# A change to a kernel

A Trainium2 kernel in raw Bass. Each change is traced through the code before it is run; then its result is given, and at the end why.

## The inputs

From the reference program:

~~~python
D_MODEL = 1024
BATCH = 1
SEQ = 1024
DEPTH = 2
DEC_BATCH = 1
DEC_SEQ = 32
PAST_LEN = 128
CHUNK = 64
N_META = 16
MIX_W = D_MODEL
ATTN_W = MIX_W // 2
LRU_W = MIX_W - ATTN_W
V_DIM = 64
N_HEADS = ATTN_W // V_DIM
QK_NOPE = 64
QK_ROPE = 32
Q_LORA = 768
KV_LORA = 256
LRU_BLOCKS = 8
LRU_BW = LRU_W // LRU_BLOCKS
LRU_C = 8.0
CONV_W = 4
D_FF = 4 * D_MODEL
ROPE_THETA = 10000.0
Q_BLOCK = 128
EPS = 1e-6
SM_SCALE = (QK_NOPE + QK_ROPE) ** -0.5
IN_SPLITS = (Q_LORA, Q_LORA + KV_LORA, Q_LORA + KV_LORA + QK_ROPE, Q_LORA + KV_LORA + QK_ROPE + LRU_W)
IN_W = Q_LORA + KV_LORA + QK_ROPE + 2 * LRU_W
kernel_name = "hybrid_streaming_mla_rglru_step"
_drawn_inputs = setup_inputs
def setup_inputs(seed: int = 0) -> dict:
    key = jax.random.key(seed)
    ks = jax.random.split(key, 27)
    f32 = jnp.float32
    def nrm(k, shape, scale):
        return jax.random.normal(k, shape, f32) * scale
    def gain(k, shape):
        return 1.0 + 0.02 * jax.random.normal(k, shape, f32)
    u = jax.random.uniform(ks[19], (DEPTH, LRU_W), f32, 0.9, 0.999)
    return {
        "x_prompt": nrm(ks[0], (BATCH, SEQ, D_MODEL), 1.0),
        "x_sample": nrm(ks[1], (DEC_BATCH, DEC_SEQ, D_MODEL), 1.0),
        "cache_ckv": nrm(ks[2], (DEPTH, DEC_BATCH, PAST_LEN, KV_LORA), 1.0),
        "cache_kpe": nrm(ks[3], (DEPTH, DEC_BATCH, PAST_LEN, QK_ROPE), 1.0),
        "state_lru_h": nrm(ks[4], (DEPTH, DEC_BATCH, LRU_W), 0.5),
        "state_conv": nrm(ks[5], (DEPTH, DEC_BATCH, CONV_W - 1, LRU_W), 1.0),
        "meta_tokens": nrm(ks[6], (N_META, D_MODEL), 1.0),
        "norm_mix_g": gain(ks[7], (DEPTH, D_MODEL)),
        "w_in": nrm(ks[8], (DEPTH, D_MODEL, IN_W), D_MODEL ** -0.5),
        "q_norm_g": gain(ks[9], (DEPTH, Q_LORA)),
        "w_uq": nrm(ks[10], (DEPTH, Q_LORA, N_HEADS * (QK_NOPE + QK_ROPE)), Q_LORA ** -0.5),
        "kv_norm_g": gain(ks[11], (DEPTH, KV_LORA)),
        "w_ukv": nrm(ks[12], (DEPTH, KV_LORA, N_HEADS * (QK_NOPE + V_DIM)), KV_LORA ** -0.5),
        "conv_w": nrm(ks[13], (DEPTH, CONV_W, LRU_W), CONV_W ** -0.5),
        "conv_b": nrm(ks[14], (DEPTH, LRU_W), 0.02),
        "w_gate_a": nrm(ks[15], (DEPTH, LRU_BLOCKS, LRU_BW, LRU_BW), LRU_BW ** -0.5),
        "b_gate_a": nrm(ks[16], (DEPTH, LRU_W), 0.02),
        "w_gate_x": nrm(ks[17], (DEPTH, LRU_BLOCKS, LRU_BW, LRU_BW), LRU_BW ** -0.5),
        "b_gate_x": nrm(ks[18], (DEPTH, LRU_W), 0.02),
        "lru_lambda": jnp.log(u) - jnp.log1p(-u),
        "attn_out_g": gain(ks[20], (DEPTH, ATTN_W)),
        "lru_out_g": gain(ks[21], (DEPTH, LRU_W)),
        "w_out": nrm(ks[22], (DEPTH, MIX_W, D_MODEL), MIX_W ** -0.5),
        "norm_mlp_g": gain(ks[23], (DEPTH, D_MODEL)),
        "w_up": nrm(ks[24], (DEPTH, D_MODEL, D_FF), D_MODEL ** -0.5),
        "w_down": nrm(ks[25], (DEPTH, D_FF, D_MODEL), D_FF ** -0.5),
        "final_norm_g": gain(ks[26], (D_MODEL,)),
    }
def setup_inputs(seed=0):
    import zlib
    import numpy as np
    out = dict(_drawn_inputs(seed))
    spreads = {}
    factors = {'q_norm_g': 4.24,
     'b_gate_a': 8.0,
     'b_gate_x': 5.473,
     'attn_out_g': 11.875,
     'lru_out_g': 11.527,
     'norm_mlp_g': 2.893,
     'final_norm_g': 7.96}
    for name, (base, spread) in spreads.items():
        noise = np.random.default_rng([zlib.crc32(name.encode()), seed]).standard_normal(out[name].shape)
        drawn = base * np.exp(spread * noise) if base else spread * noise
        out[name] = __import__('jax').numpy.asarray(drawn.astype(out[name].dtype))
    for name, factor in factors.items():
        out[name] = (out[name] * factor).astype(out[name].dtype)
    return out
~~~

## The kernel

This version passes the check below. Parts that the changes do not touch are left out, as marked.

~~~python
from contextlib import ExitStack
import numpy as np
import concourse.bass as bass
from concourse import mybir
F32 = mybir.dt.float32
F32R = mybir.dt.float32r
ALU = mybir.AluOpType
ACT = mybir.ActivationFunctionType
AX_X = mybir.AxisListType.X
P = 128
DM, SEQ, DEPTH, DEC, PAST = 1024, 1024, 2, 32, 128
NMETA, QL, KVL, ROPE, NOPE, NH, LRU, ATT, CW, DFF = 16, 768, 256, 32, 64, 8, 512, 512, 4, 4096
VD = 64
EPS = 1e-6
SM_SCALE = float((NOPE + ROPE) ** -0.5)
STREAM = NMETA + SEQ
TOK = STREAM + DEC
T = TOK + 2
CH = T // 3
KW = 1296
KCH = KW // 3
PAST_A, META2, PAST_B, KEY_END = TOK, TOK + 96, TOK + 96 + NMETA, TOK + 96 + NMETA + 32
GELU_C = float(np.sqrt(2.0 / np.pi))
B_XR, B_GR, B_CKV, B_KR = [0, 1, 2, 3], [5, 6, 8, 9], [11, 12], 14
B_GATE = [4, 7, 10, 13]
B_CQ = [15, 16, 17, 18, 19, 20]
B_UQ, B_UV, B_UK = 21, 27, 28
B_OY, B_OO, B_MLP = 29, 34, 38
GROUPS, GT = 4, 8
NB = B_MLP + GROUPS * 2 * GT
U_SMIX = 0
U_XR, U_GATE, U_GR, U_CKV = [1, 2, 3, 4], [5, 9, 13, 17], [7, 8, 11, 12], [15, 16]
U_KR, U_SKV, U_SQ = 19, 21, 28
U_CQ = [20, 22, 23, 24, 25, 26]
U_UQ = [27, 29, 30, 31, 32, 33]
U_SY, U_V, U_K = 34, 35, 45
U_OY, U_SO, U_OO, U_SMLP, U_MLP = [49, 50, 51, 52, 54, 55, 56, 57], 53, 58, 66, 67
NU = U_MLP + GROUPS * 2 * GT
READ = {U_SMIX: ("root", 1), U_KR: ("kr_ev", 1), U_SKV: ("root", 2), U_SQ: ("root", 3), U_SY: ("root", 4), U_SO: ("root", 5), U_SMLP: ("root", 6)}
# ... lines 40 to 56 left out
LAST_UNIT = {}
# ... lines 58 to 68 left out
OY_TILES = [(0, 1), (2, 3), (4, 5), (6,), (7,)]
# ... lines 70 to 73 left out
WCOLS = {b: 1024 for b in range(NB)}
# ... lines 75 to 79 left out
V_GMIX, V_QG, V_KVG, V_CW, V_CB, V_BA, V_BX, V_LAM, V_AG, V_LG, V_MG, V_GNEXT = 0, 8, 14, 16, 32, 36, 40, 44, 48, 52, 56, 64
NVEC = 72
META_ROWS = NMETA
PAIRS = [(9, META2, META_ROWS, 0, 272, 0), (9, META2, META_ROWS, 272, 384, 0), (9, META2, META_ROWS, 656, 384, 0)]
for _t in range(8):
    _q = NMETA + 128 * _t
# ... lines 86 to 89 left out
SAMPLE_PAIRS = [(8, STREAM, P, STREAM, DEC, 0), (9, META2, NMETA + 32, STREAM, DEC, 0)]
_DIAG = sorted((x for x in PAIRS if x[5]), key=lambda x: {0: 0, 2: 1, 5: 2}.get(x[0], 3 + x[0]))
_REST = [x for x in PAIRS if not x[5]]
_REST = _REST[:-1] + SAMPLE_PAIRS[:1] + _REST[-1:] + SAMPLE_PAIRS[1:]
PAIRS = [y for x in zip(_REST, _DIAG) for y in x] + _REST[len(_DIAG):]
NP = len(PAIRS)
LAG = 3
MX_FROM = 3
MX_END = MX_FROM + 11
DVE_CHAIN = 82
VTILES = [NMETA + 128 * t for t in range(8)] + [STREAM, META2]
VW = 65 * NH
def o_place(q0):
    if q0 >= STREAM:
        return 5, 272 + q0 - STREAM
    if q0 < 272:
        return 5, q0
    return (6, q0 - 272) if q0 < 656 else (7, q0 - 656)
def group(q0):
    return 3 if q0 >= STREAM else 0 if q0 < 272 else 1 if q0 < 656 else 2
FIRST = [min(i for i, x in enumerate(PAIRS) if group(x[3]) == g) for g in range(4)]
LAST = [max(i for i, x in enumerate(PAIRS) if group(x[3]) == g) for g in range(4)]
MAXES = []
for _t in range(7):
    _n = NMETA + 128 * (_t + 1)
    _b = [(0, 0, max(256, min(_n, 512)))] + ([(1, 512 if _n - 512 > 64 else _n - 256, max(256, _n - 512))] if _n > 512 else [])
    if _t == 3:
        _r = [(0, P, 0, _n - 64, 0, 3), (64, P, 512 + 192, 64, 1, 3)]
    else:
        _r = [(0, P, 0, _n - 64, 0, _t), (64, P, _n - 64, 64, 1, _t)]
    MAXES.append((NMETA + 128 * _t, _b, _r))
MAXES.append((NMETA + 896, [(0, 0, 512), (1, 512, 464)], [(0, P, 0, 976, 0, 7)]))
MAXES.append((NMETA + 896, [(0, 784, 256)], [(64, P, 192, 64, 1, 7)]))
MAXES.append((0, [(0, 0, 256)], [(0, NMETA, 0, NMETA, 0, 8)]))
MAXES.append((TOK - P, [(0, STREAM, 256)], [(96, P, 0, KEY_END - STREAM, 0, 9)]))
NMX = len(MAXES)
BUF, P32_BEFORE, PH_BEFORE = [], [], []
for _g in range(NH * NP):
# ... lines 128 to 132 left out
def trunk(nc, xT, wst, vec, fgain, ropeC, ropeS, ident_in, past_ckv, past_kpe, h0, conv0,
          yT, ckv_out, kpe_out, h_out, conv_out, x_scr, sum_scr):
    ctx = ExitStack()
    with ctx:
        enter = ctx.enter_context
        TB, KB = T * 4, KW * 4
        total = 6 * 4096 + 8 * TB + 16 * TB + 8 * TB + 64 + 4 * TB + 2 * KB + KB + 2 * TB + TB
        base = -(-nc.sbuf_base // 32) * 32
        enter(nc.sbuf_tensor("arena", [P, (total + 64) // 4], F32))
# ... lines 142 to 147 left out
        def place(name, region, offset, cols, dt=F32):
            return nc.alloc_sbuf_tensor_at(name, [P, cols], dt, offset=regions[region] + offset, align_bytes=8)
        def tiles(name, region, first, n, dt=F32):
            return [place(f"{name}{i}", region, (first + i) * TB, T, dt) for i in range(n)]
        raw = [place(f"raw{i}", "W", i * 4096, 1024) for i in range(2)]
# ... lines 153 to 162 left out
        kpe = place("kpe", "KP", 0, KW)
# ... lines 164 to 171 left out
        qn, qr = tiles("qn", "X", 0, 4), tiles("qr", "X", 4, 2)
        rtmp = place("rtmp", "X", 6 * TB, T)
        kf = [place(f"kf{i}", "R", 8 * TB + i * KB, KW) for i in range(4)]
        ra = [place(f"ra{i}", "F", 20992 + i * TB, T) for i in range(3)] + [place("ra3", "R", 20992, T)]
# ... lines 176 to 179 left out
        ks = [[place("keh", "R", ke, KW, F32R), place("kel", "R", ke + KB, KW, F32R)],
              [place("koh", "CK", 0, KW, F32R), place("kol", "CK", KB, KW, F32R)]]
# ... lines 182 to 187 left out
        def p_buffers(g):
            n32, nh = BUF[g]
            return ((pd[n32], phd[nh]) if PAIRS[g % NP][5] else (pn[n32], phn[nh])) + (pl[g % 3],)
        rc = place("rc", "X", 4 * TB + 1536 * 8, T)
        srow = place("srow", "KP", 0, T)
# ... lines 193 to 201 left out
        def sb(name, shape, dt=F32):
            return enter(nc.sbuf_tensor(name, shape, dt))
# ... lines 204 to 218 left out
        ps = enter(nc.psum_tensor("ps", [P, 8, 512], F32))
        PER = {}
        def sem(name, per_layer=0):
            s = enter(nc.semaphore(name))
            PER[name] = per_layer
            S[name] = s
        S = {}
        for name, per in (
# ... lines 227 to 233 left out
            ("ckv_ev", 2), ("ckv_sq", 2), ("ckv_sum", 1), ("ckv_n", 2), ("ckv_hi", 2), ("ckv_lo", 2),
            ("kr_ev", 1), ("kpe_new", 1), ("kpe_meta", 1), ("kpe", 16 * 8), ("kpe_out", 16), ("kv_out", 32), ("ckv_full", 1), ("hid_out", 1), ("small_out", 32), ("g_poly", 4), ("spw_abs", 1), ("spw_exp", 1), ("sp2", 1),
            ("cq_ev", 6), ("cq_sq", 6), ("cq_sum", 5), ("cq_hi", 6), ("cq_lo", 6),
            ("qn", 4), ("qr_ev", 2), ("qr", 2), ("ra", 16 * 8),
            ("y_sq", 4), ("y_sum", 3), ("y_n", 4), ("v_one", 1), ("v_hi", 10), ("v_lo", 10), ("kf", 4),
            ("kslot_hi", 2), ("kslot_lo", 2),
            ("slot_const", 1), ("row_set", 12), ("q_hi", NH), ("q_lo", NH), ("s", NH * NP), ("p", NH * NP), ("p_lo", NH * NP),
            ("pv", NH * NP), ("mxmm", NH * NMX), ("mxred", NH * NMX), ("mxc", NH), ("mxt", NH), ("mt_hi", NH), ("mt_lo", NH),
            ("aug", 16 * 6 * NH), ("o_ev", NH), ("s_ev", NH), ("sum_out", 16 * NH), ("sum_in", 16 * 4), ("inv", 4), ("inv_out", 16 * 4),
            ("inv_in", 16 * NH), ("o", 4), ("o_sq", 4), ("o_sum", 3), ("o_n", 4), ("o_hi", 4), ("o_lo", 4),
            ("y_hi", 4), ("y_lo", 4), ("oy_ev", 8), ("xm_hi", 8), ("xm_lo", 8), ("xm_sq", 8), ("xm_sum", 7),
            ("relu", GROUPS * GT), ("f_sq", GROUPS * GT), ("f_hi", GROUPS * GT), ("f_lo", GROUPS * GT), ("res_add", 8 + GROUPS * 8),
# ... lines 246 to 249 left out
        def col(c):
            return vecs[:, c:c + 1]
        def chunks(tile):
            return tile[:, 0:T].rearrange("p (c n) -> p c n", c=3)
        def slot(u):
            return ps[:, 3 * (u % 2):3 * (u % 2) + 3, 0:CH]
        def half(e):
            return slice(64 * e, 64 * e + 64)
        def wait_alone(engine, name, value):
            value = engine.to_reg(value)
            engine.wait_ge(S["const_in"], 64)
            engine.wait_ge(S[name], value)
        PE_ROWS = [slice(64, 96), slice(0, 32)]
        SHIFT_ROW = [96, 32]
        MAX_ROWS, ALL_ROWS = [96, P], [97, P]
        @block.sync
        def _(sp):
# ... lines 267 to 271 left out
            with sp.Fori(0, DEPTH) as L:
                def w(name, k):
                    assert k > 0, name
                    sp.wait_ge(S[name], L * PER[name] + k)
                for n in (0, 1):
                    sp.wait_ge(S["w_lo"], L * NB + 1)
                    sp.dma_start(raw[n][:, :], wst[L * NB + n]).then_inc(S[f"raw{n}"], 16)
                sp.wait_ge(S["xg_hi"], L * 8 + 8)
                sp.wait_ge(S["xg_lo"], L * 8 + 8)
# ... lines 281 to 284 left out
                w("mm", U_SMIX + 1)
                sp.dma_start(cosT[:, :], ropeC).then_inc(S["table_in"], 16)
                sp.dma_start(sinT[:, :], ropeS).then_inc(S["table_in"], 16)
                with sp.Fori(1, 16) as i:
                    for n in (0, 1):
                        sp.wait_ge(S["w_lo"], L * NB + 2 * i + n)
                        sp.dma_start(raw[n][:, :], wst[L * NB + 2 * i + n]).then_inc(S[f"raw{n}"], 16)
                for h in range(NH):
                    if h in (0, 4):
                        w("qr", h // 4 + 1)
                    if h == 0:
                        w("y", 4)
                    src = qr[h // 4][32 * (h % 4):32 * (h % 4) + 32, :]
                    sp.dma_start(ra[h // 2][PE_ROWS[h % 2], :], src).then_inc(S["ra"], 16)
                for h in range(NH + 1):
                    if h < NH:
                        e = h % 2
                        r = slice(SHIFT_ROW[e], SHIFT_ROW[e] + 1)
                        w("mt_lo", h + 1)
                        for part, rows in ((0, mth), (1, mtl)):
                            q, m = qs[e][part][:, :].bitcast(F32), rows[:, :].bitcast(F32)
                            sp.dma_start(q[r, NMETA:STREAM].rearrange("a (t n) -> a t n", t=8), m[0:8, :]).then_inc(S["aug"], 16)
                            sp.dma_start(q[r, 0:NMETA], m[8:9, 0:NMETA]).then_inc(S["aug"], 16)
                            sp.dma_start(q[r, STREAM:TOK], m[9:10, P - DEC:P]).then_inc(S["aug"], 16)
                    if h >= 1:
                        k = h - 1
                        w("s_ev", k + 1)
                        sp.dma_start(sum_scr[k:k + 1, :], srow[64 * (k % 2):64 * (k % 2) + 1, 0:TOK]).then_inc(S["sum_out"], 16)
                        if k % 2 == 1:
                            j = k // 2
                            w("sum_out", 16 * (k + 1))
                            flat = sum_scr[2 * j:2 * j + 2, :].rearrange("a (r n) -> (a r) n", r=8)
                            sp.dma_start(comp[:, :], flat).then_inc(S["sum_in"], 16)
                            w("inv", j + 1)
                            sp.dma_start(flat, comp[:, :]).then_inc(S["inv_out"], 16)
                            w("inv_out", 16 * (j + 1))
                            for e in range(2):
# ... lines 322 to 326 left out
                with sp.Fori(16, NB // 2) as i:
                    for n in (0, 1):
                        sp.wait_ge(S["w_lo"], L * NB + 2 * i + n)
                        sp.dma_start(raw[n][:, :], wst[L * NB + 2 * i + n]).then_inc(S[f"raw{n}"], 16)
            for m in range(8):
                sp.wait_ge(S["yout"], m + 1)
# ... lines 333 to 335 left out
        def _(pe):
            PASSES = (("h", "h"), ("h", "l"), ("l", "h"))
            with pe.Fori(0, DEPTH) as L:
                def w(name, k):
                    assert k > 0, name
                    pe.wait_ge(S[name], L * PER[name] + k)
                def take(u):
                    if u >= 2:
                        w(*READ[u - 2])
# ... lines 345 to 357 left out
                def tok(tile):
                    return lambda q: tile[:, q * CH:(q + 1) * CH]
                def to_slot(u):
                    return lambda q: ps[:, 3 * (u % 2) + q, 0:CH]
                def norm_sum(u, tile):
                    take(u)
                    for q in range(3):
                        mm = nc.tensor.matmul(ps[:, 3 * (u % 2) + q, 0:CH], ones[:, :], tile[:, q * CH:(q + 1) * CH], start=True, stop=True)
                    mm.then_inc(S["mm"], 1)
# ... lines 367 to 369 left out
                XH, XL = [tok(t) for t in xgh], [tok(t) for t in xgl]
                pe.wait_ge(S["xg_lo"], L * 8 + 8)
                def gates(c):
                    w("xc_lo", c + 1)
                    for k in range(2):
                        product(to_slot(U_GATE[c] + k), U_GATE[c] + k, B_GATE[c], 128 * k, [tok(xch)], [tok(xcl)])
# ... lines 376 to 418 left out
                take(U_K + 5)
                def max_step(h, s):
                    e = h % 2
                    q0, banks, _ = MAXES[s]
                    rows = slice(0, MAX_ROWS[e])
                    if h or s:
                        w("mxred", h * NMX + s)
                    if s == 0:
                        w("q_hi", h + 1)
                        if h >= 1:
                            w("mxt", h)
                            w("mt_lo", h)
                    for bank, k0, n in banks:
                        mm = nc.tensor.matmul(ps[:, 3 + bank, 0:n], qs[e][0][rows, q0:q0 + P], ks[e][0][rows, k0:k0 + n], start=True, stop=True)
                    mm.then_inc(S["mxmm"], 1)
                def max_rows(h):
                    w("mxc", h + 1)
                    nc.tensor.transpose(ps[:, 3, 0:P], mx[:, :], ident[:, :]).then_inc(S["mxt"], 1)
                w("kslot_lo", 2)
                for s in range(NMX):
                    max_step(0, s)
                max_rows(0)
                for gi in range(NH * NP + LAG):
                    h, i = divmod(gi, NP)
                    e = h % 2
                    if h < NH:
# ... lines 445 to 460 left out
                    if gi >= LAG:
# ... lines 462 to 464 left out
                        bank, c0 = o_place(q0)
                        _, hi, lo = p_buffers(gk)
                        w("p_lo", gk + 1)
                        if k == 0 and hk >= 1:
                            w("o_ev", hk)
                            w("s_ev", hk)
                        v0 = VW * kt + 65 * hk
                        for j, (v, p) in enumerate(((vh, hi), (vl, hi), (vh, lo))):
                            mm = nc.tensor.matmul(ps[0:65, bank, c0:c0 + n], v[0:n_rows, v0:v0 + 65], p[0:n_rows, 0:n],
                                                  start=(k in FIRST and j == 0), stop=(k in LAST and j == 2))
                        mm.then_inc(S["pv"], 1)
                w("o_ev", NH)
                w("s_ev", NH)
                w("mxt", NH)
                w("mt_lo", NH)
                for bi, ms in enumerate(OY_TILES):
# ... lines 481 to 491 left out
                w("root", 6)
                wait_alone(pe, "res_add", L * PER["res_add"] + 8)
                w("xm_lo", 8)
                MH, ML = [tok(t) for t in xmh], [tok(t) for t in xml]
                FH, FL = [tok(t) for t in fh], [tok(t) for t in fl]
                with pe.Fori(0, GROUPS) as gg:
                    for k in range(2 * GT):
                        u, b = U_MLP + k, B_MLP + k
                        pe.wait_ge(S["w_lo"], L * NB + gg * (2 * GT) + (b + 2))
                        if k < 2:
                            pe.wait_ge(S["res_add"], L * PER["res_add"] + gg * 8 + (7 + k))
                        else:
                            name, j = ("relu", k - 1) if k < GT + 2 else ("res_add", 8 + k - 2 - GT + 1)
# ... lines 505 to 521 left out
        def _(act):
# ... lines 523 to 531 left out
            with act.Fori(0, DEPTH) as L:
                def w(name, k):
                    assert k > 0, name
                    act.wait_ge(S[name], L * PER[name] + k)
                def split(b):
                    w(f"raw{b % 2}", 16 * (b // 2 + 1))
                    if b >= 2:
                        w("mm", LAST_UNIT[b - 2] + 1)
                    n = WCOLS[b]
                    nc.scalar.activation(whi[b % 2][:, 0:n], raw[b % 2][:, 0:n], ACT.Copy).then_inc(S["w_hi"], 1)
                def root(u, dst, dim):
                    w("mm", u + 1)
                    nc.scalar.activation(chunks(dst), slot(u), ACT.Sqrt, scale=1.0 / dim, bias=eps[:, 0:1]).then_inc(S["root"], 1)
                def xc_hi(c):
                    w("conv", c + 1)
                    if c:
                        w("mm", U_GATE[c - 1] + 2)
                    nc.scalar.activation(xch[:, :], xc[c][:, :], ACT.Copy).then_inc(S["xc_hi"], 1)
# ... lines 550 to 562 left out
                def gelu_a(c):
                    w("gr_ev", c + 1)
                    w("lru_w", c + 1)
                    nc.scalar.activation(t2[:, :], g[c][:, :], ACT.Square).then_inc(S["g_sq"], 1)
                def gelu_b(c):
                    w("g_cube", c + 1)
                    nc.scalar.activation(t2[:, :], t2[:, :], ACT.Tanh, scale=GELU_C).then_inc(S["g_tanh"], 1)
# ... lines 570 to 612 left out
                def cq_square(c):
                    w("cq_ev", c + 1)
                    if c == 1:
                        w("ckv_n", 2)
                    if c >= 2:
                        w("cq_sum", c - 1)
                    nc.scalar.activation((sqt if c else sqa)[:, :], cq[c][:, :], ACT.Square).then_inc(S["cq_sq"], 1)
# ... lines 620 to 658 left out
                for j in range(4):
                    w("mm", U_K + j + 1)
                    b0 = 3 * ((U_K + j) % 2)
                    nc.scalar.activation(kf[j][:, :].rearrange("p (c n) -> p c n", c=3), ps[:, b0:b0 + 3, 0:KCH], ACT.Copy).then_inc(S["kf"], 1)
                split(29)
                split(30)
                w("kpe", 16 * 8)
                w("slot_const", 1)
                for e in range(2):
                    nc.scalar.activation(ks[e][0][PE_ROWS[e], :], kpe[PE_ROWS[e], :], ACT.Copy).then_inc(S["kslot_hi"], 1)
                def shift_hi(h):
                    w("mxt", h + 1)
                    if h:
                        w("aug", 16 * 6 * h)
                    nc.scalar.activation(mth[0:10, :], ps[0:10, 3, 0:P], ACT.Copy, scale=-1.0).then_inc(S["mt_hi"], 1)
                def o_out(h):
                    w("pv", (h + 1) * NP)
                    d, r = o[h // 2], half(h % 2)
                    nc.scalar.activation(d[r, 0:272], ps[0:64, 5, 0:272], ACT.Copy)
                    nc.scalar.activation(d[r, STREAM:TOK], ps[0:64, 5, 272:272 + DEC], ACT.Copy)
                    nc.scalar.activation(d[r, 272:STREAM].rearrange("p (a n) -> p a n", a=2), ps[0:64, 6:8, 0:384], ACT.Copy).then_inc(S["o_ev"], 1)
                shift_hi(0)
                w("row_set", 12)
# ... lines 682 to 759 left out
        def _(dve):
            V = nc.vector
# ... lines 762 to 769 left out
            with dve.Fori(0, DEPTH) as L:
                def w(name, k):
                    assert k > 0, name
                    dve.wait_ge(S[name], L * PER[name] + k)
                def link(ins):
                    chain[0] += 1
                    ins.then_inc(S["dve_chain"], 1)
                    w("dve_chain", chain[0])
                def split(b):
                    w("w_hi", b + 1)
                    n = WCOLS[b]
                    V.tensor_tensor(wlo[b % 2][:, 0:n], raw[b % 2][:, 0:n], whi[b % 2][:, 0:n].bitcast(F32), ALU.subtract).then_inc(S["w_lo"], 1)
                def rstd(dst, n):
                    w("root", n)
                    V.reciprocal(dst[:, :], dst[:, :]).then_inc(S["rstd"], 1)
                    w("rstd", n)
                def scaled(u, dst, by, name):
                    w("mm", u + 1)
                    V.tensor_tensor(chunks(dst), slot(u), chunks(by), ALU.mult).then_inc(S[name], 1)
                def lo(dst, src, hi, name, gain=None):
                    if gain is None:
                        V.tensor_tensor(dst, src, hi.bitcast(F32), ALU.subtract).then_inc(S[name], 1)
                    else:
                        V.scalar_tensor_tensor(out=dst, in0=src, scalar=gain, in1=hi.bitcast(F32), op0=ALU.mult, op1=ALU.subtract)\
                            .then_inc(S[name], 1)
# ... lines 795 to 808 left out
                def xc_lo(c):
                    w("xc_hi", c + 1)
                    lo(xcl[:, :], xc[c][:, :], xch[:, :], "xc_lo")
# ... lines 812 to 827 left out
                def gelu(c):
                    w("g_tanh", c + 1)
                    link(V.scalar_tensor_tensor(out=g[c][:, :], in0=t2[:, :], scalar=1.0, in1=g[c][:, :], op0=ALU.add, op1=ALU.mult))
                    V.scalar_tensor_tensor(out=g[c][:, :], in0=g[c][:, :], scalar=0.5, in1=xc[c][:, :], op0=ALU.mult, op1=ALU.mult)\
                        .then_inc(S["y"], 1)
                HALF_SWAP = list(range(16, 32)) + list(range(16))
                def rotate(buf, tmp, name):
                    link(V.stream_shuffle(tmp, buf, HALF_SWAP))
                    link(V.tensor_tensor(tmp, tmp, sinT[:, :], ALU.mult))
                    link(V.tensor_tensor(buf, buf, cosT[:, :], ALU.mult))
                    V.tensor_tensor(buf, buf, tmp, ALU.add).then_inc(S[name], 1)
# ... lines 839 to 948 left out
                scaled(U_UQ[4], qr[0], rs, "qr_ev")
                wait_alone(dve, "qr_ev", L * PER["qr_ev"] + 1)
                rotate(qr[0][:, :], rtmp[:, :], "qr")
                split(27)
                scaled(U_UQ[5], qr[1], rs, "qr_ev")
                wait_alone(dve, "qr_ev", L * PER["qr_ev"] + 2)
                w("qr", 1)
                rotate(qr[1][:, :], rtmp[:, :], "qr")
# ... lines 957 to 967 left out
                        .then_inc(S["v_lo"], 1)
                for c in range(4):
                    V.tensor_tensor(g[c][:, :], g[c][:, :], rs[:, :], ALU.mult).then_inc(S["y_n"], 1)
                split(29)
                split(30)
                w("kpe_out", 16)
                for e in range(2):
                    w("kslot_hi", e + 1)
                    lo(ks[e][1][PE_ROWS[e], :], kpe[PE_ROWS[e], :], ks[e][0][PE_ROWS[e], :], "kslot_lo")
                def slot_parts(h):
                    j, e = h // 2, h % 2
                    return (qs[e], qn[j], half(e)), (qs[e], ra[j], PE_ROWS[e]), (ks[e], kf[j], half(e))
                def load_hi(h):
                    if h == 0:
                        w("ra", 16 * NH)
                        w("qn", 4)
                        w("kf", 4)
                    if h >= 2:
                        w("s", (h - 1) * NP)
                    if h % 2 == 1 and h >= 3:
                        V.memset(qs[1][0][32:33, :].bitcast(F32), 0.0)
                    for dst, src, rows in slot_parts(h):
                        ins = V.tensor_copy(dst[0][rows, :], src[rows, :])
                    ins.then_inc(S["q_hi"], 1)
                def load_lo(h, part):
                    dst, src, rows = slot_parts(h)[part]
                    if part == 0:
                        w("q_hi", h + 1)
                    ins = V.tensor_tensor(dst[1][rows, :], src[rows, :], dst[0][rows, :].bitcast(F32), ALU.subtract)
                    if part == 2:
                        ins.then_inc(S["q_lo"], 1)
                def reduce_max(h, s):
                    w("mxmm", h * NMX + s + 1)
                    if s == 0 and h:
                        w("mxt", h)
                    for lo_, hi_, c0, n, second, c in MAXES[s][2]:
                        dst = (mx2 if second else mx)[lo_:hi_, c:c + 1]
                        ins = V.reduce_max(dst, ps[lo_:hi_, 3:5, :].rearrange("p a n -> p (a n)")[:, c0:c0 + n], AX_X)
                    ins.then_inc(S["mxred"], 1)
                def both_halves(h):
                    w("mxred", (h + 1) * NMX)
                    V.tensor_tensor(mx[64:P, 0:8], mx[64:P, 0:8], mx2[64:P, :], ALU.max).then_inc(S["mxc"], 1)
                def shift_lo(h):
                    w("mt_hi", h + 1)
                    V.scalar_tensor_tensor(out=mtl[0:10, :], in0=ps[0:10, 3, 0:P], scalar=-1.0, in1=mth[0:10, :].bitcast(F32),
                                           op0=ALU.mult, op1=ALU.subtract).then_inc(S["mt_lo"], 1)
                def sums_out(h):
                    w("pv", (h + 1) * NP)
                    if h >= 2:
                        w("sum_out", 16 * (h - 1))
                    r = slice(64 * (h % 2), 64 * (h % 2) + 1)
                    V.tensor_copy(srow[r, 0:272], ps[64:65, 5, 0:272])
                    V.tensor_copy(srow[r, STREAM:TOK], ps[64:65, 5, 272:272 + DEC])
                    V.tensor_copy(srow[r, 272:STREAM].rearrange("p (a n) -> p a n", a=2), ps[64:65, 6:8, 0:384]).then_inc(S["s_ev"], 1)
                def invert(j):
                    w("sum_in", 16 * (j + 1))
                    V.reciprocal(comp[:, :], comp[:, :]).then_inc(S["inv"], 1)
                def divide(j):
                    w("inv_in", 32 * (j + 1))
                    w("o_ev", 2 * j + 2)
                    V.memset(o[j][:, TOK:T], 0.0)
                    V.tensor_tensor(o[j][:, 0:TOK], o[j][:, 0:TOK], rc[:, 0:TOK], ALU.mult).then_inc(S["o"], 1)
                load_hi(0)
                for part in range(3):
                    load_lo(0, part)
                for s in range(NMX):
                    reduce_max(0, s)
                both_halves(0)
                shift_lo(0)
                for h in range(NH):
                    for i in range(NP):
                        if i == 0 and h + 1 < NH:
                            load_hi(h + 1)
# ... lines 1041 to 1061 left out
                def add_up(u, m, name):
                    w("mm", u + 1)
                    V.tensor_tensor(x[m].rearrange("p (c n) -> p c n", c=3), x[m].rearrange("p (c n) -> p c n", c=3), slot(u), ALU.add)\
                        .then_inc(S[name], 1)
# ... lines 1066 to 1099 left out
                            V.tensor_tensor(wlo[b % 2][:, :], raw[b % 2][:, :], whi[b % 2][:, :].bitcast(F32), ALU.subtract).then_inc(S["w_lo"], 1)
# ... lines 1101 to 1131 left out
        def _(pool):
            G = nc.gpsimd
            def save_x(m):
                pool.dma_start(x_scr[m], x[m]).then_inc(S["x_out"], 16)
# ... lines 1136 to 1143 left out
            with pool.Fori(0, DEPTH) as L:
                def w(name, k, alone=False):
                    assert k > 0, name
                    if alone:
                        wait_alone(pool, name, L * PER[name] + k)
                    else:
                        pool.wait_ge(S[name], L * PER[name] + k)
                def sum_squares(acc, tmp, n, sq, out):
                    for m in range(1, n):
                        w(sq, m + 1)
                        if m > 1:
                            w(out, m - 1)
                        G.tensor_tensor(acc, acc, tmp, ALU.add).then_inc(S[out], 1)
                def cube(c):
                    w("g_sq", c + 1, alone=True)
                    G.tensor_scalar(t2[:, :], t2[:, :], 0.044715, 1.0, ALU.mult, ALU.add).then_inc(S["g_poly"], 1)
                    w("g_poly", c + 1)
                    G.tensor_tensor(t2[:, :], t2[:, :], g[c][:, :], ALU.mult).then_inc(S["g_cube"], 1)
# ... lines 1162 to 1166 left out
                for q in range(4):
                    r = slice(32 * q, 32 * q + 32)
                    pool.dma_start(kpe[r, PAST_A:META2], past_kpe[L, :, 0:96]).then_inc(S["kpe"], 16)
                    pool.dma_start(kpe[r, PAST_B:KEY_END], past_kpe[L, :, 96:PAST]).then_inc(S["kpe"], 16)
                pool.dma_start(kpe_out[L], kpe[0:ROPE, 0:TOK]).then_inc(S["kpe_out"], 16)
                w("ckv_full", 1, alone=True)
                for c in range(2):
                    pool.dma_start(ckv_out[L, c], ckv[c][:, 0:TOK]).then_inc(S["kv_out"], 16)
                sum_squares(sqa[:, :], sqt[:, :], 6, "cq_sq", "cq_sum")
                w("hid_out", 1, alone=True)
                pool.dma_start(h_out[L], hbuf[:, :, :]).then_inc(S["small_out"], 16)
                pool.dma_start(conv_out[L], cbuf[:, :, :, :]).then_inc(S["small_out"], 16)
                sum_squares(t3[:, :], t4[:, 0:T], 4, "y_sq", "y_sum")
                w("kf", 4)
                w("qr", 2)
                w("ra", 16 * NH, alone=True)
                n_row = 0
                for k in range(2):
                    for dst, value in ((pd[k][:, 0:64], 0.0), (phd[k][:, 0:64].bitcast(F32), 0.0), (ks[0][k][96:97, :].bitcast(F32), 1.0 - k),
# ... lines 1186 to 1189 left out
                        w("row_set", n_row, alone=True)
                G.memset(ks[1][0][32:33, :].bitcast(F32), 1.0).then_inc(S["slot_const"], 1)
                w("slot_const", 1)
                for gi in range(NH * NP):
# ... lines 1194 to 1196 left out
                    if gi >= 3:
                        w("pv", gi - 2)
                    G.tensor_tensor(lo[0:rows, 0:n], whole[0:rows, 0:n], hi[0:rows, 0:n].bitcast(F32), ALU.subtract).then_inc(S["p_lo"], 1)
                sum_squares(osq[:, :], osqt[:, :], 4, "o_sq", "o_sum")
                sum_squares(msq[:, :], rs[:, :], 8, "xm_sq", "xm_sum")
# ... lines 1202 to 1213 left out
_OUTS = [("yT", (8, P, T)), ("ckv_out", (DEPTH, 2, P, TOK)), ("kpe_out", (DEPTH, ROPE, TOK)), ("h_out", (DEPTH, P, 4, 2)),
         ("conv_out", (DEPTH, P, 4, 2, CW - 1))]
def kernel(**inputs):
# ... lines 1217 to 1222 left out
    def block(w):
        k, m = w.shape
        return w.reshape(k // P, P, m).transpose(1, 0, 2).reshape(P, -1)
    wst = np.zeros((DEPTH * NB, P, 1024), f32)
    s0, s1, s2, s3 = QL, QL + KVL, QL + KVL + ROPE, QL + KVL + ROPE + LRU
    for l in range(DEPTH):
        def put(b, w):
            wst[l * NB + b, :, 0:w.shape[1]] = w
# ... lines 1231 to 1266 left out
    def cols(v):
        return v.reshape(-1, P).T
# ... lines 1269 to 1278 left out
    inv = (f32(10000.0) ** (-np.arange(0, ROPE, 2, dtype=f32) / f32(ROPE))).astype(f32)
    ang = inv[:, None] * pos[None, :]
    cos, sin = np.cos(ang).astype(f32), np.sin(ang).astype(f32)
    arrays["ropeC"] = np.tile(np.concatenate([cos, cos], 0), (4, 1))
    arrays["ropeS"] = np.tile(np.concatenate([-sin, sin], 0), (4, 1))
# ... lines 1284 to 1289 left out
    args = [nc.dram_tensor(f"in_{n}", v.shape, F32, kind="ExternalInput").ap() for n, v in arrays.items()]
    args += [nc.dram_tensor(f"out_{n}", s, F32, kind="ExternalOutput").ap() for n, s in _OUTS]
    args += [nc.dram_tensor("x_scratch", (8, P, T), F32, kind="Internal").ap(), nc.dram_tensor("sum_scratch", (NH, TOK), F32, kind="Internal").ap()]
    trunk(nc, *args)
    res = _run(nc, [{f"in_{n}": v for n, v in arrays.items()}], core_ids=[0]).results[0]
    yT, ckv, kpe, hs, cv = (res[f"out_{n}"] for n, _ in _OUTS)
    y = yT.reshape(DM, T).T
    ckv = ckv.reshape(DEPTH, KVL, TOK).transpose(0, 2, 1)
    kpe = kpe.transpose(0, 2, 1)
# ... lines 1299 to 1304 left out
~~~

## The check

Each version is built for the chip and then run in the instruction-level simulator with its race detector on. The run must end, and the outputs must be finite and agree with the reference within bounds. A version can fail by a data race, a semaphore race, a deadlock, NaN or inf, wrong values, a read of memory that it has not written, or a refusal by the build. The simulator fills memory that was never written with NaN and refuses most reads of bytes that still belong to an earlier tile. The race detector takes semaphore waits and drains, with what follows from them, as order. Queue order serves between TensorE's matmuls and transposes, except in the row-tile case below; on another engine it does not order a compute instruction's write after an earlier compute instruction's read, whatever the distance. It also counts as data races, when nothing orders them, two engines on one PSUM bank and 32-partition quadrant, reads included; two matmuls from different row tiles of one tiling mode into one bank and quadrant; and two Pool instructions in which different Q7 cores both read or both write the same 16 partitions, the cores being counted from each operand's start partition. A wait on an engine's compute instruction covers its earlier compute instructions. Most reads of SBUF or PSUM bytes last written under another tensor's name are refused, padding included.

## Change 1, to the kernel above

~~~diff
--- before.py
+++ after.py
@@ -95,7 +95,7 @@
 NP = len(PAIRS)
 LAG = 3
 MX_FROM = 3
-MX_END = MX_FROM + 11
+MX_END = MX_FROM + 8
 DVE_CHAIN = 82
 VTILES = [NMETA + 128 * t for t in range(8)] + [STREAM, META2]
 VW = 65 * NH
@@ -111,17 +111,22 @@
 LAST = [max(i for i, x in enumerate(PAIRS) if group(x[3]) == g) for g in range(4)]
 MAXES = []
 for _t in range(7):
-    _n = NMETA + 128 * (_t + 1)
-    _b = [(0, 0, max(256, min(_n, 512)))] + ([(1, 512 if _n - 512 > 64 else _n - 256, max(256, _n - 512))] if _n > 512 else [])
+    _q, _n = NMETA + 128 * _t, NMETA + 128 * (_t + 1)
+    _b = [(0, _q, 0, max(256, min(_n, 512)))]
+    if _n > 512:
+        _b.append((1, _q, 512 if _n - 512 > 64 else _n - 256, max(256, _n - 512)))
     if _t == 3:
         _r = [(0, P, 0, _n - 64, 0, 3), (64, P, 512 + 192, 64, 1, 3)]
     else:
         _r = [(0, P, 0, _n - 64, 0, _t), (64, P, _n - 64, 64, 1, _t)]
-    MAXES.append((NMETA + 128 * _t, _b, _r))
-MAXES.append((NMETA + 896, [(0, 0, 512), (1, 512, 464)], [(0, P, 0, 976, 0, 7)]))
-MAXES.append((NMETA + 896, [(0, 784, 256)], [(64, P, 192, 64, 1, 7)]))
-MAXES.append((0, [(0, 0, 256)], [(0, NMETA, 0, NMETA, 0, 8)]))
-MAXES.append((TOK - P, [(0, STREAM, 256)], [(96, P, 0, KEY_END - STREAM, 0, 9)]))
+    MAXES.append((_b, _r))
+MAXES.append(([(0, NMETA + 896, 0, 512), (1, NMETA + 896, 512, 464)], [(0, P, 0, 976, 0, 7)]))
+MAXES.append(([(0, NMETA + 896, 784, 256)], [(64, P, 192, 64, 1, 7)]))
+MAXES.append(([(0, 0, 0, 256)], [(0, NMETA, 0, NMETA, 0, 8)]))
+MAXES.append(([(0, TOK - P, STREAM, 256)], [(96, P, 0, KEY_END - STREAM, 0, 9)]))
+def _both(a, b):
+    return a[0] + [(1, *x[1:]) for x in b[0]], a[1] + [(lo, hi, 512 + c0, *rest) for lo, hi, c0, *rest in b[1]]
+MAXES = [_both(MAXES[0], MAXES[1]), _both(MAXES[2], MAXES[9]), *MAXES[3:8], _both(MAXES[8], MAXES[10])]
 NMX = len(MAXES)
 BUF, P32_BEFORE, PH_BEFORE = [], [], []
 for _g in range(NH * NP):
@@ -234,12 +239,12 @@
             ("ckv_ev", 2), ("ckv_sq", 2), ("ckv_sum", 1), ("ckv_n", 2), ("ckv_hi", 2), ("ckv_lo", 2),
             ("kr_ev", 1), ("kpe_new", 1), ("kpe_meta", 1), ("kpe", 16 * 8), ("kpe_out", 16), ("kv_out", 32), ("ckv_full", 1), ("hid_out", 1), ("small_out", 32), ("g_poly", 4), ("spw_abs", 1), ("spw_exp", 1), ("sp2", 1),
             ("cq_ev", 6), ("cq_sq", 6), ("cq_sum", 5), ("cq_hi", 6), ("cq_lo", 6),
-            ("qn", 4), ("qr_ev", 2), ("qr", 2), ("ra", 16 * 8),
+            ("qn", 4), ("qr_ev", 2), ("qr", 2), ("ra0", 16 * 4), ("ra1", 16 * 4),
             ("y_sq", 4), ("y_sum", 3), ("y_n", 4), ("v_one", 1), ("v_hi", 10), ("v_lo", 10), ("kf", 4),
             ("kslot_hi", 2), ("kslot_lo", 2),
             ("slot_const", 1), ("row_set", 12), ("q_hi", NH), ("q_lo", NH), ("s", NH * NP), ("p", NH * NP), ("p_lo", NH * NP),
             ("pv", NH * NP), ("mxmm", NH * NMX), ("mxred", NH * NMX), ("mxc", NH), ("mxt", NH), ("mt_hi", NH), ("mt_lo", NH),
-            ("aug", 16 * 6 * NH), ("o_ev", NH), ("s_ev", NH), ("sum_out", 16 * NH), ("sum_in", 16 * 4), ("inv", 4), ("inv_out", 16 * 4),
+            ("aug", 16 * 6 * NH), ("o_ev", 2 * NH), ("s_ev", 2 * NH), ("sum_out", 16 * NH), ("sum_in", 16 * 4), ("inv", 4), ("inv_out", 16 * 4),
             ("inv_in", 16 * NH), ("o", 4), ("o_sq", 4), ("o_sum", 3), ("o_n", 4), ("o_hi", 4), ("o_lo", 4),
             ("y_hi", 4), ("y_lo", 4), ("oy_ev", 8), ("xm_hi", 8), ("xm_lo", 8), ("xm_sq", 8), ("xm_sum", 7),
             ("relu", GROUPS * GT), ("f_sq", GROUPS * GT), ("f_hi", GROUPS * GT), ("f_lo", GROUPS * GT), ("res_add", 8 + GROUPS * 8),
@@ -295,7 +300,7 @@
                     if h == 0:
                         w("y", 4)
                     src = qr[h // 4][32 * (h % 4):32 * (h % 4) + 32, :]
-                    sp.dma_start(ra[h // 2][PE_ROWS[h % 2], :], src).then_inc(S["ra"], 16)
+                    sp.dma_start(ra[h // 2][PE_ROWS[h % 2], :], src).then_inc(S[f"ra{h // 4}"], 16)
                 for h in range(NH + 1):
                     if h < NH:
                         e = h % 2
@@ -308,7 +313,7 @@
                             sp.dma_start(q[r, STREAM:TOK], m[9:10, P - DEC:P]).then_inc(S["aug"], 16)
                     if h >= 1:
                         k = h - 1
-                        w("s_ev", k + 1)
+                        w("s_ev", 2 * (k + 1))
                         sp.dma_start(sum_scr[k:k + 1, :], srow[64 * (k % 2):64 * (k % 2) + 1, 0:TOK]).then_inc(S["sum_out"], 16)
                         if k % 2 == 1:
                             j = k // 2
@@ -419,7 +424,6 @@
                 take(U_K + 5)
                 def max_step(h, s):
                     e = h % 2
-                    q0, banks, _ = MAXES[s]
                     rows = slice(0, MAX_ROWS[e])
                     if h or s:
                         w("mxred", h * NMX + s)
@@ -428,16 +432,18 @@
                         if h >= 1:
                             w("mxt", h)
                             w("mt_lo", h)
-                    for bank, k0, n in banks:
+                    for bank, q0, k0, n in MAXES[s][0]:
                         mm = nc.tensor.matmul(ps[:, 3 + bank, 0:n], qs[e][0][rows, q0:q0 + P], ks[e][0][rows, k0:k0 + n], start=True, stop=True)
                     mm.then_inc(S["mxmm"], 1)
                 def max_rows(h):
                     w("mxc", h + 1)
                     nc.tensor.transpose(ps[:, 3, 0:P], mx[:, :], ident[:, :]).then_inc(S["mxt"], 1)
-                w("kslot_lo", 2)
+                w("kslot_hi", 1)
                 for s in range(NMX):
                     max_step(0, s)
                 max_rows(0)
+                w("slot_const", 1)
+                w("kslot_lo", 2)
                 for gi in range(NH * NP + LAG):
                     h, i = divmod(gi, NP)
                     e = h % 2
@@ -465,16 +471,16 @@
                         bank, c0 = o_place(q0)
                         _, hi, lo = p_buffers(gk)
                         w("p_lo", gk + 1)
-                        if k == 0 and hk >= 1:
-                            w("o_ev", hk)
-                            w("s_ev", hk)
+                        if k in (0, 2) and hk >= 1:
+                            w("o_ev", 2 * hk - 1 + k // 2)
+                            w("s_ev", 2 * hk - 1 + k // 2)
                         v0 = VW * kt + 65 * hk
                         for j, (v, p) in enumerate(((vh, hi), (vl, hi), (vh, lo))):
                             mm = nc.tensor.matmul(ps[0:65, bank, c0:c0 + n], v[0:n_rows, v0:v0 + 65], p[0:n_rows, 0:n],
                                                   start=(k in FIRST and j == 0), stop=(k in LAST and j == 2))
                         mm.then_inc(S["pv"], 1)
-                w("o_ev", NH)
-                w("s_ev", NH)
+                w("o_ev", 2 * NH)
+                w("s_ev", 2 * NH)
                 w("mxt", NH)
                 w("mt_lo", NH)
                 for bi, ms in enumerate(OY_TILES):
@@ -660,12 +666,11 @@
                     w("mm", U_K + j + 1)
                     b0 = 3 * ((U_K + j) % 2)
                     nc.scalar.activation(kf[j][:, :].rearrange("p (c n) -> p c n", c=3), ps[:, b0:b0 + 3, 0:KCH], ACT.Copy).then_inc(S["kf"], 1)
+                w("kpe", 16 * 8)
+                for e in range(2):
+                    nc.scalar.activation(ks[e][0][PE_ROWS[e], :], kpe[PE_ROWS[e], :], ACT.Copy).then_inc(S["kslot_hi"], 1)
                 split(29)
                 split(30)
-                w("kpe", 16 * 8)
-                w("slot_const", 1)
-                for e in range(2):
-                    nc.scalar.activation(ks[e][0][PE_ROWS[e], :], kpe[PE_ROWS[e], :], ACT.Copy).then_inc(S["kslot_hi"], 1)
                 def shift_hi(h):
                     w("mxt", h + 1)
                     if h:
@@ -675,7 +680,7 @@
                     w("pv", (h + 1) * NP)
                     d, r = o[h // 2], half(h % 2)
                     nc.scalar.activation(d[r, 0:272], ps[0:64, 5, 0:272], ACT.Copy)
-                    nc.scalar.activation(d[r, STREAM:TOK], ps[0:64, 5, 272:272 + DEC], ACT.Copy)
+                    nc.scalar.activation(d[r, STREAM:TOK], ps[0:64, 5, 272:272 + DEC], ACT.Copy).then_inc(S["o_ev"], 1)
                     nc.scalar.activation(d[r, 272:STREAM].rearrange("p (a n) -> p a n", a=2), ps[0:64, 6:8, 0:384], ACT.Copy).then_inc(S["o_ev"], 1)
                 shift_hi(0)
                 w("row_set", 12)
@@ -968,20 +973,16 @@
                         .then_inc(S["v_lo"], 1)
                 for c in range(4):
                     V.tensor_tensor(g[c][:, :], g[c][:, :], rs[:, :], ALU.mult).then_inc(S["y_n"], 1)
-                split(29)
-                split(30)
-                w("kpe_out", 16)
-                for e in range(2):
-                    w("kslot_hi", e + 1)
-                    lo(ks[e][1][PE_ROWS[e], :], kpe[PE_ROWS[e], :], ks[e][0][PE_ROWS[e], :], "kslot_lo")
                 def slot_parts(h):
                     j, e = h // 2, h % 2
                     return (qs[e], qn[j], half(e)), (qs[e], ra[j], PE_ROWS[e]), (ks[e], kf[j], half(e))
                 def load_hi(h):
                     if h == 0:
-                        w("ra", 16 * NH)
+                        w("ra0", 64)
                         w("qn", 4)
                         w("kf", 4)
+                    if h == 4:
+                        w("ra1", 64)
                     if h >= 2:
                         w("s", (h - 1) * NP)
                     if h % 2 == 1 and h >= 3:
@@ -1000,7 +1001,7 @@
                     w("mxmm", h * NMX + s + 1)
                     if s == 0 and h:
                         w("mxt", h)
-                    for lo_, hi_, c0, n, second, c in MAXES[s][2]:
+                    for lo_, hi_, c0, n, second, c in MAXES[s][1]:
                         dst = (mx2 if second else mx)[lo_:hi_, c:c + 1]
                         ins = V.reduce_max(dst, ps[lo_:hi_, 3:5, :].rearrange("p a n -> p (a n)")[:, c0:c0 + n], AX_X)
                     ins.then_inc(S["mxred"], 1)
@@ -1017,23 +1018,28 @@
                         w("sum_out", 16 * (h - 1))
                     r = slice(64 * (h % 2), 64 * (h % 2) + 1)
                     V.tensor_copy(srow[r, 0:272], ps[64:65, 5, 0:272])
-                    V.tensor_copy(srow[r, STREAM:TOK], ps[64:65, 5, 272:272 + DEC])
+                    V.tensor_copy(srow[r, STREAM:TOK], ps[64:65, 5, 272:272 + DEC]).then_inc(S["s_ev"], 1)
                     V.tensor_copy(srow[r, 272:STREAM].rearrange("p (a n) -> p a n", a=2), ps[64:65, 6:8, 0:384]).then_inc(S["s_ev"], 1)
                 def invert(j):
                     w("sum_in", 16 * (j + 1))
                     V.reciprocal(comp[:, :], comp[:, :]).then_inc(S["inv"], 1)
                 def divide(j):
                     w("inv_in", 32 * (j + 1))
-                    w("o_ev", 2 * j + 2)
+                    w("o_ev", 2 * (2 * j + 2))
                     V.memset(o[j][:, TOK:T], 0.0)
                     V.tensor_tensor(o[j][:, 0:TOK], o[j][:, 0:TOK], rc[:, 0:TOK], ALU.mult).then_inc(S["o"], 1)
                 load_hi(0)
-                for part in range(3):
-                    load_lo(0, part)
                 for s in range(NMX):
                     reduce_max(0, s)
+                    if s < 3:
+                        load_lo(0, s)
+                    if s in (3, 4):
+                        w("kslot_hi", s - 2)
+                        lo(ks[s - 3][1][PE_ROWS[s - 3], :], kpe[PE_ROWS[s - 3], :], ks[s - 3][0][PE_ROWS[s - 3], :], "kslot_lo")
                 both_halves(0)
                 shift_lo(0)
+                split(29)
+                split(30)
                 for h in range(NH):
                     for i in range(NP):
                         if i == 0 and h + 1 < NH:
@@ -1179,7 +1185,7 @@
                 sum_squares(t3[:, :], t4[:, 0:T], 4, "y_sq", "y_sum")
                 w("kf", 4)
                 w("qr", 2)
-                w("ra", 16 * NH, alone=True)
+                w("ra1", 64, alone=True)
                 n_row = 0
                 for k in range(2):
                     for dst, value in ((pd[k][:, 0:64], 0.0), (phd[k][:, 0:64].bitcast(F32), 0.0), (ks[0][k][96:97, :].bitcast(F32), 1.0 - k),
~~~

### Trace

1. The hunks in order.
- `MX_END` becomes `MX_FROM + 8`.
- `MAXES` moves q0 into the bank tuples, and `_both` merges six steps into three (banks 3 and 4).
- The semaphore `ra` becomes `ra0` and `ra1`. `o_ev` and `s_ev` double to 2 * NH per layer.
- SP increments `ra{h // 4}` and waits `s_ev` at 2 * (k + 1).
- PE reads the new `MAXES` tuples, waits `kslot_hi` 1 before the first max steps, and waits `slot_const` and `kslot_lo` after `max_rows(0)`. PV waits at k 0 and k 2.
- ACT does the two `kslot_hi` copies before `split(29)` and `split(30)` and drops its `slot_const` wait. `o_out` increments twice.
- DVE loses `split(29)`, `split(30)`, `w("kpe_out", 16)` and the `kslot_lo` loop ahead of `load_hi(0)`. The splits return after `shift_lo(0)`, and the `load_lo` and `kslot_lo` work returns inside the reduce loop. `sums_out` increments twice.
- Pool waits `ra1` 64 in place of `ra` 128.

2. Count of `MAXES`. The old list has 7 + 4 = 11 entries. The new one is `_both(0,1)`, `_both(2,9)`, entries 3 to 7 and `_both(8,10)`, which is 8, matching `MX_FROM + 8`. Is any merged entry already using bank 1? Entries 0, 1 and 2 have _n 144, 272 and 400, all at most 512; entries 8, 9 and 10 have one bank. The second member moves to bank 1 and its reduction to column 512 + c0, and the view `ps[lo_:hi_, 3:5, :]` flattens 1024 columns. Entry 10 reads columns 512 to 688 (KEY_END - STREAM = 176) out of 256 written. The merge is sound.

3. PV waits. `o_ev` after head hk-1 reads 2hk-1 once bank 5 is copied and 2hk once banks 6 and 7 are. With k = 0 the wait is 2hk-1, with k = 2 it is 2hk. Which banks do k = 0 and 1 write? `_REST[0]` is q0 = 0, bank 5; `_DIAG[0]` has key tile 0, whose queries start at 16, bank 5; k = 2 is q0 = 272, bank 6. The increments sit on the second and third copies, and a wait covers earlier instructions of that engine. These counts agree, and `divide` and SP use the doubled values.

4. PE's first max steps. `max_step(0, s)` uses rows 0:96 of `qs[0][0]` and `ks[0][0]`. Rows 0:64 of the key and all the query rows come from `load_hi(0)` (`q_hi` 1); rows 64:96 of the key come from ACT's first copy (`kslot_hi` 1). Row 96 is not read until after `slot_const` is waited on. The reads have writers ahead of them, provided `load_hi(0)` gets to run.

5. That proviso is the next question: what must happen before `load_hi(0)`? It now waits `w("ra0", 64)`, that is, four SP DMAs. SP issues them in `for h in range(NH)`, which stands after `with sp.Fori(1, 16) as i`. That loop sends blocks 2 to 31, each behind `sp.wait_ge(S["w_lo"], L * NB + 2 * i + n)`.

6. The offset of `w_lo`. For L = 0, blocks 0 and 1 wait for `w_lo` >= 1 before anything has been loaded, so one increment must precede the loop; PE's MLP wait for block b is b + 2, which says the same. So `w_lo` = 1 + splits done by DVE. Trips by hand: i = 1, n = 0, block 2: `w_lo` >= 2, split 0 done, which frees `raw[0]`. Middle, i = 8, n = 0, block 16: >= 16, splits 0 to 14 done. Last trip i = 15: block 30 needs >= 30 (splits 0 to 28), block 31 needs >= 31 (splits 0 to 29). If the offset were 0, block 31 would need split 30 too, which is only stricter.

7. Where does DVE do split 29 now? Before the change, `split(29)` and `split(30)` preceded `load_hi(0)`, so block 31's wait could be met and SP went on to the `ra` DMAs. After the change the DVE order is `load_hi(0)`, the `reduce_max(0, s)` loop, `both_halves(0)`, `shift_lo(0)`, `split(29)`, `split(30)`. DVE stands at `w("ra0", 64)` with `w_lo` = 30 at most. SP stands at i = 15, n = 1, waiting for 31. SP cannot issue a `ra` DMA until DVE splits block 29, and DVE cannot split block 29 until four `ra` DMAs land.

8. Can anything break that cycle? Only DVE's `split` and its MLP form show an increment of `w_lo` per block; block order is fixed by `w("w_hi", b + 1)`. `ra0` is incremented on the one printed SP line. Each engine's program order holds its later instructions behind an unmet wait. ACT can finish `split(29)` and block 30, because block 30 is sent at `w_lo` 30, but that only raises `w_hi`. PE waits at `q_hi` 1 and Pool at `ra1` 64. Nothing is left to move, in layer 0 already.

9. The removed `w("kpe_out", 16)`. It was DVE's wait for the Pool DMA that reads `kpe[0:ROPE, 0:TOK]`. `srow` is placed at `"KP"`, offset 0, the same bytes as `kpe`, and `sums_out(0)` writes row 0. No printed line now orders that write after the DMA's read. The Trainium skill's page on DMA says the completion semaphore is the ordering an author has, so this would be a race, but `sums_out(0)` comes long after the hang.

10. Pool's `ra1` alone. `ra0` DMAs read `qr[0]` at X + 4 * TB, and the same DMA page says DMAs on one queue are not ordered, so `ra1` reaching 64 does not say that `ra0`'s reads ended. Whether `pd` overlays `qr[0]` is on lines left out. The memsets also lie behind a wait that is never met.

11. Weighing. The merge, the doubled counts and the early max steps hold. Two ordering losses would be races, one of them on printed placements, but both accesses come after the point where all engines stop. The cycle SP `w_lo` 31, DVE `ra0` 64, DVE `split(29)` does not depend on timing and is met first, in layer 0. The forecast is a hang.

Verdict before the run: it deadlocks (chance of passing: 3 in 100).

### Result

The version deadlocked.

~~~text
DeadlockException: Deadlock detected!
simulate(): machine quiescent with 11 timeline(s) still parked — deadlock:
  Core 0: DVE waits for SP, SP waits for DVE.
  The program has branches, so an instruction said to be still to come may never run.
  Core 0: DVE is stuck at I-9684 (EventSemaphore, just before kernel.py:991): ra0 (Sem168) is 0 and must be >= 64. SP I-314 (DMACopy, kernel.py:303) would add 16, but comes 6 instructions after I-12035, where SP is stuck; 3 more instructions would add to it.
  Core 0: SP is stuck at I-12035 (FusedRegOps, just before kernel.py:296): w_lo (Sem104) is 30 and must be >= 31. DVE I-8909 (TensorTensor, kernel.py:786) adds 1 on each pass of its loop, and DVE is stuck in that loop at I-9684; 69 more instructions would add to it.
  Core 0: ACT is stuck at I-7037 (Activation, kernel.py:678): mxt (Sem190) is 0 and must be >= 1. PE I-2587 (Matmult, kernel.py:440) would add 1, but comes 23 instructions after I-2547, where PE is stuck; 7 more instructions would add to it.
  Core 0: PL is stuck at I-10993 (Memset, kernel.py:1194): ra1 (Sem169) is 0 and must be >= 64. SP I-321 (DMACopy, kernel.py:303) would add 1
~~~

## Trying a fix

Step 7 found it: SP stuck at `w_lo` 30 of 31, DVE at `ra0` 0 of 64, because `split(29)` moved behind `load_hi(0)`. Only that split must precede it. Steps 9 and 10 name lost DMA waits, restored too; `koh` likely overlays `ckv`, hence `kv_out`.

~~~diff
--- before.py
+++ after.py
@@ -668,4 +668,5 @@
                     nc.scalar.activation(kf[j][:, :].rearrange("p (c n) -> p c n", c=3), ps[:, b0:b0 + 3, 0:KCH], ACT.Copy).then_inc(S["kf"], 1)
                 w("kpe", 16 * 8)
+                w("kv_out", 32)
                 for e in range(2):
                     nc.scalar.activation(ks[e][0][PE_ROWS[e], :], kpe[PE_ROWS[e], :], ACT.Copy).then_inc(S["kslot_hi"], 1)
@@ -1029,4 +1030,5 @@
                     V.memset(o[j][:, TOK:T], 0.0)
                     V.tensor_tensor(o[j][:, 0:TOK], o[j][:, 0:TOK], rc[:, 0:TOK], ALU.mult).then_inc(S["o"], 1)
+                split(29)
                 load_hi(0)
                 for s in range(NMX):
@@ -1039,5 +1041,5 @@
                 both_halves(0)
                 shift_lo(0)
-                split(29)
+                w("kpe_out", 16)
                 split(30)
                 for h in range(NH):
@@ -1186,4 +1188,5 @@
                 w("kf", 4)
                 w("qr", 2)
+                w("ra0", 64, alone=True)
                 w("ra1", 64, alone=True)
                 n_row = 0
~~~

Split 29 raises `w_lo` to 31 before DVE waits for `ra0`, so SP leaves its loop and issues the DMAs. ACT reaches its own split 29 without them. The restored waits name DMAs that Pool or SP issues beforehand, so no new cycle is seen. The risk is a hidden race: ACT's early `kslot_hi` copies lost the order that `slot_const` gave, and some placements are left out. A pass is likelier than not. Chance of passing: 70 in 100.

The patched version failed with a data race.

~~~text
RaceCondition: Single-core race (core 0)
WRITE(qeh_133) without proper synchronization with prior op WRITE(qeh_133) which is Pool instruction #56, but this WRITE is only synchronized with Pool instructions through #51. The current op is SDMA packets on HWDGE queue of SP (qSPDynamicHW) engines 0,1,2,3,4,5,6,7 (#57 on engine 0).
Prior Instruction I-11017 :  PL Memset wait:S[row_set]>=R[Pool_tmp_11013] out=[dt.float32@qeh_133_set+103104:[[1074, 1], [1, 1074]]] mode=Const constant=0  update:S[row_set]++1
Current Instruction I-328 :  SP DMACopy wait:S[mt_lo]>=R[SP_tmp_325] out=[dt.float32@qeh_133_set+103120:[[1074, 1], [128, 8], [1, 128]]] in=[dt.float32@mth_set:[[128, 8], [1, 1], [1, 128]]] queue=qSPDynamicHW mode=Copy oob_is_err=True cce_op=AluOpType.bypass single_packet=False ant_dge_precooked=False  update:S[aug]+=16
~~~

### A second try, on top of the first

The first try's cause was right: the deadlock is gone, and a race that it hid shows. Pool I-11017 clears a row of `qeh` in the `row_set` memsets; SP I-328 writes `mth` rows into that tensor's shift row, row 96 for head 0, behind `w("mt_lo", 1)` alone. SP knows Pool only through #51, while the memset is #56. `mt_lo` rests on `shift_lo(0)`, `shift_hi(0)` and `max_rows(0)`. Before the change PE waited `kslot_lo` ahead of these, which rested on ACT's `slot_const` wait. The change dropped that wait and put PE's `slot_const` wait after `max_rows(0)`, so the path carries no row memset. SP can wait itself: `slot_const` 1 follows all twelve `row_set` memsets on Pool and covers head 1's shift row too.

~~~diff
--- before.py
+++ after.py
@@ -306,4 +306,6 @@
                         e = h % 2
                         r = slice(SHIFT_ROW[e], SHIFT_ROW[e] + 1)
+                        if h == 0:
+                            w("slot_const", 1)
                         w("mt_lo", h + 1)
                         for part, rows in ((0, mth), (1, mtl)):
~~~

The wait orders SP's shift rows after Pool's memsets in each layer, since `slot_const` counts one per layer. Pool needs `ra0` and `ra1`, which SP issues earlier, so no cycle arises. PE and ACT already wait for the memsets before they use those rows in the head loop. The remaining risk is another order that `slot_const` used to carry on left-out lines, or the merged maxima and split PV waits, which the run may not have reached. Chance of passing: 77 in 100.

The patched version passed the check.

The pass confirms that both faults are cured; the patched version was not run on a chip. The wait that step 10 names was dropped, but its order was not lost: on the same rings the writes of the `ra1` DMAs come after the reads of the `ra0` DMAs, so Pool's `ra0` wait is more than needed. The `kv_out` wait guesses at left-out placements, and neither it nor `kpe_out` was tested alone. `split(29)` ahead of `load_hi(0)` gives up a part of the change.

## Why change 1 failed

The first rule comes from the code: each engine runs its own stream in order, so an unmet wait holds all that follows it. `split(29)` ahead of `load_hi(0)` had kept SP's loop moving. A chip would hang too: the Trainium skill's page on debugging hangs lists an unsatisfiable set of semaphore waits as a cause.

The second rule is that two writes of the same bytes by different engines need a path of waits between them. When a wait on that path is dropped, all that rested on it needs another order, such as another path of waits, a DMA's write as much as a matmul's read.

The trace in hindsight. The forecast was right. Steps 5 to 7 decided it, and the inferred offset of 1 in step 6 is borne out.

The trace missed the second fault. Step 4 asked only who reads row 96 before `slot_const`, not who writes it, so step 11's "the early max steps hold" went too far.

Step 10's "does not say that `ra0`'s reads ended" is false. The `ra0` and `ra1` DMAs have one shape and one queue, so they use the same rings, where a later packet's write comes after an earlier packet's read. Step 11's "Two ordering losses would be races" falls with it.

Step 9's race is not settled: the first try put the `kpe_out` wait back before `sums_out(0)` could run without it, and a left-out wait on a later DMA of Pool's queue could give the same order.

To carry over. When a step that frees a buffer is moved later on one engine, check every DMA queue that waits for it: whatever that queue issues after the wait must not be needed by the engine before the moved step. When a wait is dropped or moved, check the writes that rested on it as well as the reads.
